# A change to a kernel

A Trainium2 kernel in raw Bass. Each change is traced through the code before it is run; then its result is given, and at the end why.

## The inputs

From the reference program:

~~~python
D_MODEL = 1024
BATCH = 1
SEQ = 256
DEPTH = 2
N_MIXERS = 2
D_FF = 2816
HG_HEADS = 8
HG_KEY = D_MODEL // HG_HEADS
HG_VAL = D_MODEL // HG_HEADS
HG_CHUNK = 64
FOX_HEADS = 16
FOX_HEAD_DIM = D_MODEL // FOX_HEADS
Q_BLOCK = 128
N_HG_LAYERS = (DEPTH + 1) // 2
N_FOX_LAYERS = DEPTH // 2
EPS = 1e-6
MASK_VALUE = -1e30
MIN_GATE = 1e-30
DEPTH_2 = 1
CHUNK = 64
SB_HEADS = 8
SB_HEAD_DIM = 64
SB_WIDTH = SB_HEADS * SB_HEAD_DIM
DA_HEADS = 4
DA_HEAD_DIM = 64
DA_V_DIM = 2 * DA_HEAD_DIM
DA_QK_WIDTH = DA_HEADS * 2 * DA_HEAD_DIM
DA_V_WIDTH = DA_HEADS * DA_V_DIM
N_SUB = 3
NEG = -1e30
IN_SIZES = (SB_WIDTH, SB_WIDTH, SB_WIDTH, DA_QK_WIDTH, DA_QK_WIDTH, DA_V_WIDTH, D_MODEL, D_MODEL)
IN_WIDTH = sum(IN_SIZES)
IN_SPLITS = tuple(int(v) for v in np.cumsum(IN_SIZES)[:-1])
_drawn_inputs = setup_inputs
def setup_inputs(seed=0):
    out = dict(first_inputs(seed))
    for name, value in second_inputs(seed + 1).items():
        if name != "x":
            out[name + "_2"] = value
    return out
def setup_inputs(seed=0):
    import zlib
    import numpy as np
    out = dict(_drawn_inputs(seed))
    spreads = {}
    factors = {'fox_q_norm_g': 7.245,
     'fox_k_norm_g': 8.0,
     'b_ada_2': 4.715,
     'da_lambda_q1_2': 40.574,
     'da_lambda_k1_2': 64.0,
     'da_lambda_q2_2': 2.96,
     'da_subln_2': 12.908}
    for name, (base, spread) in spreads.items():
        noise = np.random.default_rng([zlib.crc32(name.encode()), seed]).standard_normal(out[name].shape)
        drawn = base * np.exp(spread * noise) if base else spread * noise
        out[name] = __import__('jax').numpy.asarray(drawn.astype(out[name].dtype))
    for name, factor in factors.items():
        out[name] = (out[name] * factor).astype(out[name].dtype)
    return out
~~~

## The kernel

This version passes the check below. Parts that the changes do not touch are left out, as marked.

~~~python
import math
from contextlib import ExitStack
import numpy as np
import concourse.bass as bass
import concourse.mybir as mybir
from concourse.alu_op_type import AluOpType as ALU
F32 = mybir.dt.float32
F32R = mybir.dt.float32r
U8 = mybir.dt.uint8
ACT = mybir.ActivationFunctionType
AX_X = mybir.AxisListType.X
P = 128
T = 256
TILES = T // P
D = 1024
KD = D // P
F = 2816
FC = 256
NF = F // FC
COLS = 512
HALF = D // COLS
SLOT = 4 * COLS
SLOTS = 4
EPS = 1e-6
HG_H = 8
FOX_H, FOX_D = 16, 64
SB_H, SB_D = 8, 64
DA_H, DA_D, DA_V = 4, 64, 128
CHUNK = 64
LAMBDA_INIT = 0.8 - 0.6 * math.exp(-0.3 * 0)
# ... lines 31 to 34 left out
RESID = (0.5, 1.0, 0.5)
ADA_W = 3 * D
# ... lines 37 to 42 stand in the diff
LEVELS = (0, 64, 32, 16, 8, 4, 2, 1)
def shape_tables():
    i, j = np.arange(P)[:, None], np.arange(P)[None, :]
    t = {
        "ident": (i == j) * 1.0, "ones": np.ones((P, P)), "cum": (i <= j) * 1.0,
# ... lines 48 to 52 left out
    levels = []
    for h in LEVELS:
        same = (i // (2 * h) == j // (2 * h)) & (i % (2 * h) < h) & (j % (2 * h) >= h) if h else i == j
        levels.append(same)
    levels = np.concatenate(levels, axis=1).astype(np.float32)
# ... lines 58 to 60 left out
        for first, n, at in ((0, P, 0), (P, T, P)):
# ... lines 62 to 65 left out
    def __init__(self, kind, chunks, filled, seen, name, turned=None, norm=None):
        self.kind, self.chunks, self.filled = kind, chunks, tuple(filled)
        self.ffn, self.kept = seen["ffn"], seen["kept"]
        self.result = seen["result"]
        self.name, self.turned, self.norm = name, turned, norm
def plan():
    filled, stages = [0] * SLOTS, []
    seen = {"ffn": 0, "kept": 0, "result": 0}
    def add(kind, chunks, **more):
# ... lines 75 to 102 left out
        self.engine, self.sem, self.n = engine, sem, 0
# ... lines 104 to 113 left out
def build(nc, a, out):
# ... lines 115 to 117 left out
    with ctx:
        def sb(name, shape, dtype=F32):
            return ctx.enter_context(nc.sbuf_tensor(name, shape, dtype))
        def sem(name):
            return ctx.enter_context(nc.semaphore(name))
# ... lines 123 to 126 left out
        w_hi = sb("w_hi", [P, SLOTS, SLOT], F32R)
        w_lo = sb("w_lo", [P, SLOTS, SLOT], F32R)
        gate = sb("gate", [P, TILES, FC])
        hidden = sb("hidden", [P, TILES, FC])
        hT_hi = sb("hT_hi", [P, 2, T], F32R)
# ... lines 132 to 138 stand in the diff
        mod_gate = sb("mod_gate", [P, 3, KD])
        c_silu = sb("c_silu", [P, KD])
        lb = sb("lb", [P, 6, HG_H])
        small = sb("small", [P, 512])
# ... lines 143 to 149 stand in the diff
        ident = C["ident"]
        ROWS_A = 116
# ... lines 152 to 157 left out
        n_ss, n_std, n_rstd = small[:, 0:4], small[:, 4:8], small[:, 8:12]
        eps_col = small[:, 12:13]
# ... lines 160 to 166 stand in the diff
                                        for i in range(4))
        d_ss, d_std, d_rstd = (small[:, 464 + 8 * i:472 + 8 * i] for i in range(3))
        def region(at, *shape):
            n = math.prod(shape)
            r = arena[:, at:at + n]
# ... lines 172 to 183 left out
        hg_p = region(0, TILES, 4 * D)
        hg_g0, hg_g1 = region(0, 2048), region(4096, 2048)
        hg_qT, hg_kT, hg_b = region(8192, 2048), region(10240, 2048), region(12288, 2048)
# ... lines 187 to 199 stand in the diff
        tm_r = [0, 1536, 5120, 6656]
# ... lines 201 to 204 left out
        split_used = [sem(f"split_used{s}") for s in range(SLOTS)]
        x_loaded = [sem("x_loaded0"), sem("x_loaded1")]
        ident_loaded, rows_loaded, consts_loaded = sem("ident_loaded"), sem("rows_loaded"), sem("consts_loaded")
        levels_loaded = sem("levels_loaded")
        small_loaded = sem("small_loaded")
        cols_turned, cols_ready = sem("cols_turned"), sem("cols_ready")
        c_ready, eps_ready, lb_exp = sem("c_ready"), sem("eps_ready"), sem("lb_exp")
        lam_sum, lam_exp, lam_one, lam_wide, lam_ready = (sem(n) for n in (
            "lam_sum", "lam_exp", "lam_one", "lam_wide", "lam_ready"))
        zf_loaded, zf_rounded, zf_split = sem("zf_loaded"), sem("zf_rounded"), sem("zf_split")
        lb_diff, levels_ready = sem("lb_diff"), sem("levels_ready")
# ... lines 216 to 219 left out
        actT_hi_ready, actT_ready = sem("actT_hi_ready"), sem("actT_ready")
# ... lines 221 to 227 stand in the diff
        gates0_done = sem("gates0_done")
# ... lines 229 to 236 left out
            "hg_f", "hg_ln", "hg_kT_ready", "hg_b_ready", "hg_zeroed"))
# ... lines 238 to 245 stand in the diff
            "fx_scored", "fx_max", "fx_exp", "fx_pT", "fx_pT_act", "fx_pT_dve", "fx_pv", "fx_gate", "fx_o"))
# ... lines 247 to 269 left out
        def acc(half, t):
            return ps[:, HALF * t + half, :]
# ... lines 272 to 274 left out
        def result_done(engine, st, t):
            if t == 0:
                engine.wait_ge(result0_done, st.result + 1)
            else:
                engine.wait_ge(split_used[3], st.filled[3] + (2 if st.kind == "ffn" else 1))
# ... lines 280 to 288 left out
        def _(sp):
# ... lines 290 to 292 left out
            def up_weights(st, c):
                w_gate, w_up, _ = ffn_w[st.ffn]
                for half, (s, n) in enumerate((first_slot(st, c), (1, st.filled[1] + c))):
# ... lines 296 to 299 left out
                    nc.sync.dma_start(to[:, :, FC:COLS], w_up[:, ks, bass.ds(c * FC, FC)]).then_inc(raw_loaded[s], 16)
            def down_weights(st, c, s, fills):
                free(s, st.filled[s] + fills)
                rows = ffn_w[st.ffn][2].rearrange("(c k p) n -> p c k n", p=P, k=2)[:, bass.ds(c, 1), :, :]
                to = raw[:, s:s + 1, :].rearrange("p c (k n) -> p c k n", k=2)
                for k in range(2):
                    nc.sync.dma_start(to[:, :, k, :], rows[:, :, k, :]).then_inc(raw_loaded[s], 16)
            def proj_pair(st, i):
                for s in range(SLOTS):
# ... lines 309 to 311 left out
                    for part in range(2):
                        ks = slice(k + 2 * part, k + 2 * part + 2)
                        nc.sync.dma_start(to[:, 2 * part:2 * part + 2, :],
                                          proj_w[st.name][:, ks, bass.ds(c * COLS, COLS)]).then_inc(raw_loaded[s], 16)
# ... lines 316 to 348 left out
        @block.gpsimd
# ... lines 350 to 357 stand in the diff
                    .then_inc(lo_ready[s], 1)
# ... lines 359 to 364 stand in the diff
            pool.wait_ge(hg_kT_ready, 1)
            for n, h in enumerate(LEVELS[1:] + (P,)):
# ... lines 367 to 375 left out
            def ada_unit(piece, i, s):
# ... lines 377 to 383 left out
                nc.gpsimd.tensor_tensor(r[:, 0:4, :], r[:, 0:4, :], r[:, 4:8, :], ALU.add).then_inc(ada_by4, 1)
                pool.wait_ge(ada_by4, n + 1)
                nc.gpsimd.tensor_tensor(r[:, 0:2, :], r[:, 0:2, :], r[:, 2:4, :], ALU.add).then_inc(ada_by2, 1)
# ... lines 387 to 409 left out
        def _(pe):
            def three(to, hi, lo, whi, wlo, start, stop):
                nc.tensor.matmul(to, hi, whi, start=start, stop=False, skip_group_check=True)
                nc.tensor.matmul(to, hi, wlo, start=False, stop=False, skip_group_check=True)
                return nc.tensor.matmul(to, lo, whi, start=False, stop=stop, skip_group_check=True)
# ... lines 415 to 425 left out
            def tile_product(st, to, b, t, between=None):
                tok = slice(t * P, (t + 1) * P)
                for k in range(KD):
# ... lines 429 to 436 left out
                    if k % 4 == 3 and t == TILES - 1:
                        last.then_inc(split_used[s], 1)
# ... lines 439 to 450 left out
            def ffn(st):
                filled, n = st.filled, st.ffn * NF
                def up(c, s):
                    if s == 0 and positive(2 * (n + c)):
                        pe.wait_ge(hidden_ready, 2 * (n + c))
                    slot, fills = (1, filled[1] + c) if s else first_slot(st, c)
                    pe.wait_ge(lo_ready[slot], fills + 1)
                    for t in range(TILES):
                        for kk in range(4):
                            k = 4 * s + kk
                            w = slice(kk * COLS, (kk + 1) * COLS)
                            tok = slice(t * P, (t + 1) * P)
                            last = three(ps[:, UP_BANK + t, :], actT_hi[:, k, tok], actT_lo[:, k, tok],
                                         w_hi[:, slot, w], w_lo[:, slot, w], k == 0, k == KD - 1)
# ... lines 465 to 490 stand in the diff
                first_chunk(st, [ps[:, UP_BANK + t, :] for t in range(TILES)], up0_done)
# ... lines 492 to 494 left out
                turn_hidden(0)
                up(1, 1)
                down(0, True)
                with pe.Fori(2, NF - 1) as c:
                    up(c, 0)
                    turn_hidden(c - 1)
                    up(c, 1)
                    down(c - 1, False)
                up(NF - 1, 0)
# ... lines 504 to 519 stand in the diff
                filled = st.filled
                def chunk(i, b):
# ... lines 522 to 524 left out
                    for s in (2 * b, 2 * b + 1):
                        pe.wait_ge(lo_ready[s], filled[s] + i + 1)
                        for t in range(TILES):
                            tok = slice(t * P, (t + 1) * P)
# ... lines 529 to 535 left out
                        last.then_inc(split_used[s], 1)
# ... lines 537 to 543 left out
            def gate_part(st, b, half, t, to):
                s, n = 2 * b + half, st.chunks // 2
                tok = slice(t * P, (t + 1) * P)
# ... lines 547 to 551 left out
                if t == TILES - 1:
                    last.then_inc(split_used[s], 1)
# ... lines 554 to 559 left out
            def out_proj(st, src):
                turn_tile(st, src, 0)
                tile_product(st, acc(0, 0), 0, 0, lambda: turn_tile(st, src, 1))
                tile_product(st, acc(1, 0), 1, 0).then_inc(result0_done, 1)
# ... lines 564 to 580 left out
                    last = nc.tensor.matmul(ps[:, HT_BANK + k // 4, (k % 4) * P:(k % 4 + 1) * P], C["ones"],
                                            gate_diag[:, k, :], start=True, stop=True)
                last.then_inc(gate_wide, 1)
            def hgrn(st):
# ... lines 585 to 626 left out
                pe.wait_ge(hg_masked, len(LEVELS) + 1)
# ... lines 628 to 635 left out
            def fox(st):
# ... lines 637 to 639 left out
                pe.wait_ge(small_loaded, 16 * 5)
                for t in range(TILES):
                    to = ps[:, SMALL_BANK, t * FOX_H:(t + 1) * FOX_H]
# ... lines 643 to 654 stand in the diff
                for half in range(2):
                    gate_part(st, 1, half, 0, acc(1, 0))
                pe.wait_ge(fx_negc_ready, 1)
                for kind in (1, 0):
                    if kind == 0:
                        pe.wait_ge(fx_gate, 3)
                    for k in range(KD):
# ... lines 662 to 670 left out
                def score(g):
                    if g:
                        pe.wait_ge(fx_max, g)
# ... lines 674 to 680 stand in the diff
                            nc.tensor.matmul(to, fx_qT[rows, h // 2, qb * P:(qb + 1) * P], fx_kT[rows, h // 2, keys],
                                             start=True, stop=False, skip_group_check=True)
                            last = nc.tensor.matmul(to, sel, fx_negc[:, keys], start=False, stop=True,
                                                    skip_group_check=True)
                    last.then_inc(fx_scored, 1)
                def turn_p(g):
                    pe.wait_ge(fx_exp, 8 * (g + 1))
                    if g == 0:
# ... lines 689 to 718 left out
                for g in range(4):
                    turn_p(g)
                    if g + 2 < 4:
                        score(g + 2)
# ... lines 723 to 729 stand in the diff
                starts = (0, 512, 1536, 2048)
# ... lines 731 to 739 left out
                def sb_scores(j):
                    if j >= 2:
                        pe.wait_ge(sb_w, 2 * (j - 1))
                    for hh in range(2):
                        rows = slice(64 * hh, 64 * hh + 64)
# ... lines 745 to 772 left out
                def gates(n):
                    for _ in range(n):
                        b, half, t = parts.pop(0)
# ... lines 776 to 789 left out
                def da_scores(h):
# ... lines 791 to 793 left out
                    for sub in range(2):
                        rows = slice(64 * sub, 64 * sub + 64)
# ... lines 796 to 832 left out
            def branch(st):
                pe.wait_ge(yd_ready, 2)
                for s in range(SLOTS):
                    pe.wait_ge(lo_ready[s], st.filled[s] + 1)
                    for t in range(TILES):
                        tok = slice(t * P, (t + 1) * P)
# ... lines 839 to 867 left out
        def _(act):
            step = InOrder(act, act_step)
            def split_hi(s, n):
                act.wait_ge(raw_loaded[s], 32 * (n + 1))
                if positive(n):
                    act.wait_ge(split_used[s], n)
                nc.scalar.copy(w_hi[:, s, :], raw[:, s, :]).then_inc(hi_ready[s], 1)
            def turn(st, b):
                act.wait_ge(turned, 4 * st.turned + b + 1)
                src, ks, tok = turned_bank(b)
# ... lines 878 to 894 left out
            def norm(st, t):
# ... lines 896 to 902 left out
                nc.scalar.activation(n_std[:, t:t + 1], n_ss[:, t:t + 1], ACT.Sqrt, bias=eps_col, scale=1.0 / D).then_inc(stds, 1)
            def post(st, t):
                i = st.result - 6
                if i < 0:
                    return
                result_done(act, st, t)
                nc.scalar.activation(junk[:, t, :].rearrange("p (h n) -> p h n", h=HALF), ps[:, HALF * t:HALF * t + HALF, :],
                                     ACT.Square, accum_out=n_ss[:, 2 + t:3 + t]).then_inc(post_sq, 1)
                act.wait_ge(post_sq, 2 * i + t + 1)
                nc.scalar.activation(n_std[:, 2 + t:3 + t], n_ss[:, 2 + t:3 + t], ACT.Sqrt, bias=eps_col, scale=1.0 / D)\
                    .then_inc(post_std, 1)
            def load_sqrt():
                nc.scalar.activation(sqrt_col, eps_col, ACT.Sqrt).then_inc(sqrt_loaded, 1)
            def second_chunk(st):
# ... lines 917 to 927 stand in the diff
                    if b == 2:
# ... lines 929 to 941 left out
            def wide(st):
                if st.norm >= 6:
                    act.wait_ge(gate_wide, st.norm - 6 + 1)
                    act.wait_ge(ada_summed, ADA_N * 3)
                    nc.scalar.copy(gate_row.rearrange("p (h n) -> p h n", h=HALF), ps[:, HT_BANK:HT_BANK + 2, :])\
                        .then_inc(gate_row_ready, 1)
# ... lines 948 to 954 stand in the diff
                    nc.scalar.activation(gate[:, 0, :], ps[:, UP_BANK, 0:FC], ACT.Silu).then_inc(gate_ready, 1)
                    act.wait_ge(split_used[1], filled[1] + c + 1)
                    nc.scalar.activation(gate[:, 1, :], ps[:, UP_BANK + 1, 0:FC], ACT.Silu).then_inc(gate_ready, 1)
# ... lines 958 to 960 left out
                with act.Fori(1, NF - 1) as c:
                    split_hi(2, filled[2] + c - 1)
                    turned_hi(c - 1)
                    split_hi(0, filled[0] + c)
                    silu(c)
                    split_hi(1, filled[1] + c + 1)
                split_hi(2, filled[2] + NF - 2)
# ... lines 968 to 986 stand in the diff
                    for b in range(2):
                        for s in ((2, 3), (0, 1))[b]:
                            split_hi(s, filled[s] + i + b)
                        act.wait_ge(proj0_done, st.kept + 2 * i + b + 1)
                        nc.scalar.copy(keep[:, 0, bass.ds((2 * i + b) * COLS, COLS)], acc(b, 0)).then_inc(kept0, 1)
# ... lines 992 to 999 left out
            def gates(st, b, t, keep, func, bank, ready):
                if t == 0:
                    act.wait_ge(gates0_done, 2 * ("hg_in", "fox_in", "tm_in").index(st.name) + b + 1)
                else:
                    act.wait_ge(split_used[2 * b + 1], st.filled[2 * b + 1] + st.chunks // 2)
                at = (st.chunks - 2 + b) * COLS
                nc.scalar.activation(keep[:, t, at:at + COLS], bank(b, t), func).then_inc(ready, 1)
            def hgrn(st):
                for b in range(4):
                    act.wait_ge(hg_turned, b + 1)
                    nc.scalar.activation(hg_qT[:, b * COLS:(b + 1) * COLS], ps[:, b, :], ACT.Silu).then_inc(hg_q, 1)
# ... lines 1011 to 1022 left out
                for n in range(len(LEVELS)):
                    g = (hg_g0, hg_g1)[n % 2]
                    act.wait_ge(hg_diff, 2 * n + 2)
                    nc.scalar.activation(g, g, ACT.Exp).then_inc(hg_decay, 1)
# ... lines 1027 to 1039 left out
            def fox(st):
# ... lines 1041 to 1043 left out
                for t in range(TILES):
                    nc.scalar.activation(fx_sq[:, t, :], fx_p[:, t, 0:2 * D], ACT.Square).then_inc(fx_squared, 1)
                act.wait_ge(fx_z, 1)
# ... lines 1047 to 1052 stand in the diff
                    gates(st, b, t, fx_p, ACT.Sigmoid, acc, fx_gate)
                for b in range(4):
# ... lines 1055 to 1070 left out
                for g in range(4):
                    act.wait_ge(fx_pT, g + 1)
                    nc.scalar.copy(fx_s[g % 2][:, 0:COLS], ps[:, 3, :]).then_inc(fx_pT_act, 1)
# ... lines 1074 to 1078 left out
            def token_mixer(st):
# ... lines 1080 to 1093 left out
                def weights(j):
# ... lines 1095 to 1097 left out
                    nc.scalar.activation(diag, diag, ACT.Exp).then_inc(sb_w, 1)
                    nc.scalar.activation(w[:, :, P:T], ps[:, 2 * (j % 2):2 * (j % 2) + 2, P:T], ACT.Exp).then_inc(sb_w, 1)
# ... lines 1100 to 1126 left out
                for h in range(DA_H):
# ... lines 1128 to 1132 left out
                    nc.scalar.copy(region(tm_r[2 * (h % 2) + 1], P + T), ps[:, 6 + h % 2, 0:P + T]).then_inc(da_pT_ready, 1)
# ... lines 1134 to 1151 left out
            nc.scalar.dma_start(ident, a["consts"][:, 0:P]).then_inc(ident_loaded, 16)
# ... lines 1153 to 1160 left out
            for v in (a["fox_q_norm_g"], a["fox_k_norm_g"]):
                for i in range(2):
                    nc.scalar.dma_start(rows_a[at:at + 1, i * FOX_D:(i + 1) * FOX_D], v).then_inc(rows_loaded, 16)
# ... lines 1164 to 1172 stand in the diff
            act.wait_ge(eps_ready, 1)
            load_sqrt()
            after_out(None, stages[0])
            act.wait_ge(cols_ready, 1)
            nc.scalar.activation(c_silu[:, :], c_cols, ACT.Silu).then_inc(c_ready, 1)
# ... lines 1178 to 1184 stand in the diff
                nxt = following[id(st)]
                if st.kind == "ffn":
                    ffn(st)
# ... lines 1188 to 1208 left out
        def _(dve):
            step = InOrder(dve, dve_step)
            def split_lo(s, n):
                dve.wait_ge(hi_ready[s], n + 1)
                nc.vector.tensor_tensor(w_lo[:, s, :], raw[:, s, :], w_hi[:, s, :].bitcast(F32), ALU.subtract)\
                    .then_inc(lo_ready[s], 1)
            def turn(st, b):
                dve.wait_ge(actT_hi_ready, 4 * st.turned + b + 1)
                src, ks, tok = turned_bank(b)
                lo, hi = actT_lo[:, ks, tok], actT_hi[:, ks, tok].bitcast(F32)
# ... lines 1219 to 1263 left out
            def residual(st, t):
                if st.result < 6:
                    result_done(dve, st, t)
                    for half in range(HALF):
                        at = x[:, t, half * COLS:(half + 1) * COLS]
                        last = nc.vector.scalar_tensor_tensor(at, acc(half, t), 1.0 if st.kind == "out" else 0.5, at,
                                                              ALU.mult, ALU.add)
                        if half == 0:
                            step.mark(last)
                    step.wait()
                    last.then_inc(x_ready, 1)
                else:
                    dve.wait_ge(post_std, 2 * (st.result - 6) + t + 1)
                    step(nc.vector.reciprocal(n_rstd[:, 2 + t:3 + t], n_std[:, 2 + t:3 + t]))
                    for half in range(HALF):
                        at = slice(half * COLS, (half + 1) * COLS)
                        step.mark(nc.vector.scalar_tensor_tensor(xn[:, t, at], acc(half, t), n_rstd[:, 2 + t:3 + t],
                                                                 gate_row[:, at], ALU.mult, ALU.mult))
                    step.wait()
                    nc.vector.tensor_tensor(x[:, t, :], x[:, t, :], xn[:, t, :], ALU.add).then_inc(x_ready, 1)
            def second_chunk(st):
# ... lines 1285 to 1296 stand in the diff
                for b in range(1, 4):
# ... lines 1298 to 1313 left out
            def ffn(st):
                filled, n = st.filled, st.ffn * NF
                def turned_lo(c):
                    dve.wait_ge(hT_hi_ready, st.ffn * (NF - 1) + c + 1)
                    nc.vector.tensor_tensor(hT_lo[:, :, :], ps[:, HT_BANK, :].rearrange("p (f t) -> p f t", f=2),
                                            hT_hi[:, :, :].bitcast(F32), ALU.subtract).then_inc(hT_ready, 1)
                def product(c):
                    for t in range(TILES):
                        dve.wait_ge(gate_ready, 2 * (n + c) + t + 1)
                        nc.vector.tensor_tensor(hidden[:, t, :], gate[:, t, :], ps[:, UP_BANK + t, FC:COLS], ALU.mult)\
                            .then_inc(hidden_ready, 1)
# ... lines 1325 to 1327 left out
                with dve.Fori(1, NF - 1) as c:
                    split_lo(2, filled[2] + c - 1)
                    turned_lo(c - 1)
                    split_lo(0, filled[0] + c)
                    product(c)
                    split_lo(1, filled[1] + c + 1)
                split_lo(2, filled[2] + NF - 2)
# ... lines 1335 to 1349 stand in the diff
                    for b in range(2):
                        for s in ((2, 3), (0, 1))[b]:
                            split_lo(s, filled[s] + i + b)
                        dve.wait_ge(split_used[2 * b + 1], filled[2 * b + 1] + i + 1)
                        nc.vector.tensor_copy(keep[:, 1, bass.ds((2 * i + b) * COLS, COLS)], acc(b, 1)).then_inc(kept1, 1)
# ... lines 1355 to 1358 left out
            def hgrn(st):
                dve.wait_ge(consts_loaded, 16)
                dve.wait_ge(levels_ready, 1)
# ... lines 1362 to 1376 left out
                nc.vector.tensor_copy(small[:, 501:502], eps_col).then_inc(hg_kT_ready, 1)
# ... lines 1378 to 1381 left out
                    step.mark(nc.vector.tensor_tensor_scan(hg_b[:, at], C["ones"], hg_sc_flat[:, at], 0.0, ALU.mult, ALU.add))
                step.wait()
                nc.vector.tensor_copy(small[:, 502:503], eps_col).then_inc(hg_b_ready, 1)
                spans = LEVELS[1:] + (P,)
                def halves(r, h):
                    return r.rearrange("p (n two h) -> p n two h", two=2, h=h)
                def diffs(n):
# ... lines 1389 to 1396 left out
                    else:
                        nc.vector.tensor_tensor(g[:, :, 1, :], second, r, ALU.subtract).then_inc(hg_diff, 1)
                    nc.vector.tensor_tensor(g[:, :, 0, :], r, first, ALU.subtract).then_inc(hg_diff, 1)
# ... lines 1400 to 1403 left out
                def masked(n):
# ... lines 1405 to 1417 left out
                    nc.vector.tensor_copy(small[:, 503:504], eps_col).then_inc(hg_masked, 1)
# ... lines 1419 to 1430 left out
                for t in range(TILES):
                    dve.wait_ge(hg_sq, t + 1)
                    n = slice(t * HG_H, (t + 1) * HG_H)
                    nc.vector.tensor_reduce(h_ss[:, n], hg_g0[:, t * D:(t + 1) * D].rearrange("p (g n) -> p g n", n=P),
                                            AX_X, ALU.add).then_inc(hg_mean, 1)
# ... lines 1436 to 1450 left out
                split_lo(3, nxt.filled[3])
                for b in range(4):
                    turn(by_name["hg_out"], b)
            def fox(st):
# ... lines 1455 to 1467 stand in the diff
                    qk = fx_p[:, t, 0:2 * D].rearrange("p (g n) -> p g n", n=FOX_D)
                    nc.vector.tensor_tensor(qk, qk, f_rstd[:, 32 * t:32 * t + 32].unsqueeze(2).to_broadcast([P, 32, FOX_D]),
# ... lines 1470 to 1516 left out
                for t in range(TILES):
                    dve.wait_ge(fx_gate, 4)
                    o = fx_p[:, t, 2 * D:3 * D]
                    nc.vector.tensor_tensor(o, o, fx_p[:, t, 3 * D:4 * D], ALU.mult).then_inc(src_ready, 1)
                for b in range(4):
                    turn(by_name["fox_out"], b)
            def token_mixer(st):
# ... lines 1524 to 1586 left out
                nc.vector.tensor_reduce(d_ss, region(tm_r[2], 8, DA_V), AX_X, ALU.add).then_inc(yd_mean, 1)
# ... lines 1588 to 1594 left out
                for b in range(2):
                    dve.wait_ge(yd_hi, b + 1)
                    nc.vector.scalar_tensor_tensor(actT_lo[:, 4 + 2 * b:6 + 2 * b, :], ps[:, b, :].rearrange("p (k t) -> p k t", k=2),
                                                   subln_s_col, actT_hi[:, 4 + 2 * b:6 + 2 * b, :].bitcast(F32), ALU.mult,
                                                   ALU.subtract).then_inc(yd_ready, 1)
            def branch(st):
                dve.wait_ge(tm_gates, 2)
                for half in range(HALF):
                    for s in (2 * half, 2 * half + 1):
                        dve.wait_ge(split_used[s], st.filled[s] + 1)
# ... lines 1605 to 1631 left out
            nc.vector.tensor_tensor(lb[:, 0, :], lb_cols, lb_cols, ALU.subtract).then_inc(lb_diff, 1)
            dve.wait_ge(lb_exp, 1)
            step(nc.vector.reciprocal(lb[:, 2, :], lb[:, 1, :]))
            step(nc.vector.tensor_tensor(lb[:, 3, :], lb[:, 1, :], lb[:, 2, :], ALU.mult))
            step(nc.vector.tensor_tensor(lb[:, 4, :], lb[:, 3, :], lb[:, 3, :], ALU.subtract))
# ... lines 1637 to 1650 stand in the diff
                if st.kind == "ffn":
                    ffn(st)
# ... lines 1653 to 1683 left out
~~~

## The check

Each version is built for the chip and then run in the instruction-level simulator with its race detector on. The run must end, and the outputs must be finite and agree with the reference within bounds. A version can fail by a data race, a semaphore race, a deadlock, NaN or inf, wrong values, a read of memory that it has not written, or a refusal by the build. The simulator fills memory that was never written with NaN and refuses most reads of bytes that still belong to an earlier tile.

## Change 1, to the kernel above

~~~diff
--- before.py
+++ after.py
@@ -37,6 +37,7 @@
 ADA_U = 128
 ADA_N = ADA_W // ADA_U
 FOX_IN = 4 * D + FOX_H
+FOX_C = 32 + FOX_H
 TM_IN = 5120
 UP_BANK, HT_BANK, SMALL_BANK = 4, 6, 7
 CONSTS = ("ident", "ones", "cum", "neg_suffix", "neg_ones", "before", "before_add", "no_mask", "causal_add")
@@ -132,7 +133,6 @@
         hT_lo = sb("hT_lo", [P, 2, T], F32R)
         arena = sb("arena", [P, 17408])
         consts = sb("consts_sb", [P, len(CONSTS) * P])
-        levels = sb("levels_sb", [P, len(LEVELS) * P], U8)
         cols = sb("cols", [P, 192])
         modc = sb("modc", [P, 3, 3, KD])
         mod_scale = sb("mod_scale", [P, 3, KD])
@@ -143,7 +143,9 @@
         zf_raw = sb("zf_raw", [P, KD, FOX_H])
         zf_hi = sb("zf_hi", [P, KD, FOX_H], F32R)
         zf_lo = sb("zf_lo", [P, KD, FOX_H], F32R)
-        one_row = sb("one_row", [1, 328])
+        one_row = sb("one_row", [1, FOX_H + 8])
+        hT_last_hi = sb("hT_last_hi", [P, 2, P], F32R)
+        hT_last_lo = sb("hT_last_lo", [P, 2, P], F32R)
         ps = ctx.enter_context(nc.psum_tensor("ps", [P, 8, COLS], F32))
         C = {n: consts[:, i * P:(i + 1) * P] for i, n in enumerate(CONSTS)}
         causal_wide = consts[:, 7 * P:9 * P]
@@ -160,7 +162,8 @@
         lam_col, neg_lam_col, q_g8_col, subln_s_col = (small[:, 13 + i:14 + i] for i in range(4))
         sqrt_col = small[:, 17:18]
         f_ss, f_std, f_rstd = small[:, 32:96], small[:, 96:160], small[:, 160:224]
-        f_e, f_lf = (small[:, 224 + 32 * i:256 + 32 * i].rearrange("p (t h) -> p t h", t=2) for i in range(2))
+        f_e = small[:, 224:256].rearrange("p (t h) -> p t h", t=2)
+        f_lf = small[:, 256:256 + 2 * FOX_C].rearrange("p (t h) -> p t h", t=2)
         f_nmax, f_sum, f_rinv, f_max = (small[:, 32 + 32 * i:64 + 32 * i] for i in range(4))
         h_ss, h_std, h_rstd = (small[:, 352 + 16 * i:368 + 16 * i] for i in range(3))
         d_max, d_nmax, d_sum, d_rinv = (small[:, 400 + 16 * i:416 + 16 * i].rearrange("p (h n) -> p h n", h=DA_H)
@@ -187,13 +190,18 @@
         hg_sc = region(14336, TILES, HG_H, P)
         hg_sc_flat = region(14336, 2048)
         levels_raw = region(14336, len(LEVELS) * P)
+        levels = hidden.rearrange("p t f -> p (t f)")[:, 0:len(LEVELS) * P // 4].bitcast(U8)
+        lam_row = arena[0:1, 8192:8192 + 4 * SB_D]
+        fox_b = one_row[0:1, 0:FOX_H]
+        lam_one_col, lam_sums, lam_exps = (one_row[0:1, FOX_H + a:FOX_H + b] for a, b in ((0, 1), (1, 3), (3, 5)))
         hg_cross = region(16384, HG_H, P)
         hg_o = region(4096, TILES, D)
         fx_p = region(0, TILES, 4 * D)
         fx_sq = region(8192, TILES, 2 * D)
         fx_qT, fx_kT = region(8192, KD, T), region(10240, KD, T)
         fx_s = [region(0, 1536), region(4096, 1536)]
-        fx_negc = gate[0:FOX_H, 0, :]
+        fx_negc = hT_lo[0:FOX_C, 0, :]
+        fx_pick = hT_lo[0:FOX_C, 1, 0:FOX_H]
         tm_p = region(0, TILES, TM_IN)
         tm_qaT, tm_kaT, tm_qdT, tm_kdT = (region(10240 + 1024 * i, 4, T) for i in range(4))
         tm_bias = region(14336, DA_H, P + T)
@@ -221,7 +229,7 @@
         up0_done = sem("up0_done")
         gate_ready, hidden_ready = sem("gate_ready"), sem("hidden_ready")
         hT_turned, hT_hi_ready, hT_ready = sem("hT_turned"), sem("hT_hi_ready"), sem("hT_ready")
-        hT0_used, hT_last_hi, hT_last_ready = sem("hT0_used"), sem("hT_last_hi"), sem("hT_last_ready")
+        hT_last_rounded, hT_last_ready = sem("hT_last_rounded"), sem("hT_last_ready")
         result0_done = sem("result0_done")
         proj0_done = sem("proj0_done")
         kept0, kept1 = sem("kept0"), sem("kept1")
@@ -238,8 +246,8 @@
         hg_diff, hg_decay, hg_kmul, hg_qmul, hg_scored, hg_masked = (sem(n) for n in (
             "hg_diff", "hg_decay", "hg_kmul", "hg_qmul", "hg_scored", "hg_masked"))
         hg_out, hg_sq, hg_mean, hg_std, hg_gate = (sem(n) for n in ("hg_out", "hg_sq", "hg_mean", "hg_std", "hg_gate"))
-        fx_z, fx_sp, fx_lf, fx_c, fx_negc_ready = (sem(n) for n in (
-            "fx_z", "fx_sp", "fx_lf", "fx_c", "fx_negc_ready"))
+        fx_z, fx_sp, fx_lf, fx_c, fx_negc_hi, fx_negc_ready = (sem(n) for n in (
+            "fx_z", "fx_sp", "fx_lf", "fx_c", "fx_negc_hi", "fx_negc_ready"))
         fx_squared, fx_mean, fx_std, fx_normed, fx_turned, fx_qT_ready, fx_kT_ready = (sem(n) for n in (
             "fx_squared", "fx_mean", "fx_std", "fx_normed", "fx_turned", "fx_qT_ready", "fx_kT_ready"))
         fx_scored, fx_max, fx_exp, fx_pT, fx_pT_act, fx_pT_dve, fx_pv, fx_gate, fx_o = (sem(n) for n in (
@@ -350,8 +358,6 @@
         def _(pool):
             step = InOrder(pool, pool_step)
             nc.gpsimd.memset(eps_col, EPS).then_inc(eps_ready, 1)
-            pool.wait_ge(levels_loaded, 16)
-            nc.gpsimd.tensor_copy(levels[:, :], levels_raw).then_inc(levels_ready, 1)
             def split_lo(s, n):
                 pool.wait_ge(hi_ready[s], n + 1)
                 nc.gpsimd.tensor_tensor(w_lo[:, s, :], raw[:, s, :], w_hi[:, s, :].bitcast(F32), ALU.subtract)\
@@ -359,6 +365,9 @@
             def split_gate_weights(st):
                 for s in (2, 3):
                     split_lo(s, st.filled[s] + st.chunks // 2 - 1)
+            pool.wait_ge(levels_loaded, 16)
+            pool.wait_ge(hT_turned, NF + 1)
+            nc.gpsimd.tensor_copy(levels, levels_raw).then_inc(levels_ready, 1)
             split_gate_weights(by_name["hg_in"])
             pool.wait_ge(hg_b_ready, 1)
             nc.gpsimd.memset(hg_sc_flat, 0.0).then_inc(hg_zeroed, 1)
@@ -465,26 +474,31 @@
                         if s == 1 and t == 0:
                             last.then_inc(up0_done, 1)
                     last.then_inc(split_used[slot], 1)
-                def turn_hidden(c, halves=[ps[:, HT_BANK, f * T:(f + 1) * T] for f in range(2)]):
+                def turn_hidden(c):
                     pe.wait_ge(hidden_ready, 2 * (n + c + 1))
                     for f in range(2):
                         for t in range(TILES):
-                            last = nc.tensor.transpose(halves[f][:, t * P:(t + 1) * P],
+                            last = nc.tensor.transpose(ps[:, HT_BANK, f * T + t * P:f * T + (t + 1) * P],
                                                        hidden[:, t, f * P:(f + 1) * P], ident)
+                    last.then_inc(hT_turned, 1)
+                def turn_hidden_tile(c, t):
+                    pe.wait_ge(hidden_ready, 2 * (n + c) + t + 1)
+                    for f in range(2):
+                        last = nc.tensor.transpose(ps[:, HT_BANK + t, f * P:(f + 1) * P], hidden[:, t, f * P:(f + 1) * P],
+                                                   ident)
                     last.then_inc(hT_turned, 1)
                 def down(c, start):
                     pe.wait_ge(hT_ready, st.ffn * (NF - 1) + c + 1)
                     pe.wait_ge(lo_ready[2], filled[2] + c + 1)
                     for f in range(2):
-                        last = down_half(2, f, start)
+                        for t in range(TILES):
+                            last = down_half(2, f, t, start and f == 0)
                     last.then_inc(split_used[2], 1)
-                def down_half(s, f, start, tiles=range(TILES), stop=False):
-                    for t in tiles:
-                        tok = slice(t * P, (t + 1) * P)
-                        for half in range(HALF):
-                            w = slice(f * D + half * COLS, f * D + (half + 1) * COLS)
-                            last = three(acc(half, t), hT_hi[:, f, tok], hT_lo[:, f, tok], w_hi[:, s, w],
-                                         w_lo[:, s, w], start and f == 0, stop)
+                def down_half(s, f, t, start=False, stop=False, hi=hT_hi, lo=hT_lo, at=0):
+                    tok = slice((t - at) * P, (t - at + 1) * P)
+                    for half in range(HALF):
+                        w = slice(f * D + half * COLS, f * D + (half + 1) * COLS)
+                        last = three(acc(half, t), hi[:, f, tok], lo[:, f, tok], w_hi[:, s, w], w_lo[:, s, w], start, stop)
                     return last
                 if n:
                     pe.wait_ge(hidden_ready, 2 * n)
@@ -504,16 +518,19 @@
                 turn_hidden(NF - 2)
                 up(NF - 1, 1)
                 pe.wait_ge(hT_ready, (st.ffn + 1) * (NF - 1))
+                turn_hidden_tile(NF - 1, 0)
                 pe.wait_ge(lo_ready[2], filled[2] + NF - 1)
-                down_half(2, 0, False).then_inc(hT0_used, 1)
-                turn_hidden(NF - 1, [ps[:, HT_BANK + f, 0:T] for f in range(2)])
-                down_half(2, 1, False).then_inc(split_used[2], 1)
                 pe.wait_ge(lo_ready[3], filled[3] + 2)
                 for t in range(TILES):
                     for f in range(2):
-                        if t == 0:
-                            pe.wait_ge(hT_last_ready, 2 * st.ffn + f + 1)
-                        last = down_half(3, f, False, (t,), f == 1)
+                        last = down_half(2, f, t)
+                    if t == 0:
+                        turn_hidden_tile(NF - 1, 1)
+                    else:
+                        last.then_inc(split_used[2], 1)
+                    pe.wait_ge(hT_last_ready, 2 * st.ffn + t + 1)
+                    for f in range(2):
+                        last = down_half(3, f, t, stop=f == 1, hi=hT_last_hi, lo=hT_last_lo, at=t)
                     last.then_inc(split_used[3] if t else result0_done, 1)
                 turn_next(st, 0)
             def proj(st):
@@ -643,12 +660,12 @@
                     tok = slice(t * P, (t + 1) * P)
                     for k in range(KD):
                         three(to, actT_hi[:, k, tok], actT_lo[:, k, tok], zf_hi[:, k, :], zf_lo[:, k, :], k == 0, False)
-                    last = nc.tensor.matmul(to, C["ones"][0:1, :], one_row[0:1, 0:FOX_H], start=False, stop=True,
+                    last = nc.tensor.matmul(to, C["ones"][0:1, :], fox_b, start=False, stop=True,
                                             skip_group_check=True)
                 last.then_inc(fx_z, 1)
                 gate_chunk(st, 0)
-                pe.wait_ge(fx_lf, 1)
-                to = ps[0:FOX_H, HT_BANK, 0:T]
+                pe.wait_ge(fx_lf, 3)
+                to = ps[0:FOX_C, HT_BANK, 0:T]
                 nc.tensor.matmul(to[:, 0:P], f_lf[:, 0, :], C["cum"], start=True, stop=True)
                 nc.tensor.matmul(to[:, P:T], f_lf[:, 0, :], C["ones"], start=True, stop=False)
                 nc.tensor.matmul(to[:, P:T], f_lf[:, 1, :], C["cum"], start=False, stop=True).then_inc(fx_c, 1)
@@ -674,7 +691,7 @@
                     for hh in range(4):
                         h = fox_head(g, hh)
                         rows = slice(64 * (h % 2), 64 * (h % 2) + 64)
-                        sel = ident[0:FOX_H, h:h + 1].to_broadcast([FOX_H, P])
+                        sel = fx_pick[:, h:h + 1].to_broadcast([FOX_C, P])
                         for qb, to in ((0, ps[:, 0, hh * P:(hh + 1) * P]),
                                        (1, ps[:, 1 + hh // 2, (hh % 2) * T:(hh % 2 + 1) * T])):
                             keys = slice(0, (qb + 1) * P)
@@ -723,7 +740,7 @@
                     weigh(g)
             def token_mixer(st):
                 pe.wait_ge(lam_one, 1)
-                nc.tensor.matmul(ps[:, SMALL_BANK, 0:1], C["ones"][0:1, :], one_row[0:1, 320:321], start=True, stop=True)\
+                nc.tensor.matmul(ps[:, SMALL_BANK, 0:1], C["ones"][0:1, :], lam_one_col, start=True, stop=True)\
                     .then_inc(lam_wide, 1)
                 wait_kept(st)
                 pe.wait_ge(lam_ready, 1)
@@ -917,11 +934,12 @@
                 if st.kind == "ffn":
                     split_hi(3, st.filled[3])
             def after_ffn(st, nxt):
-                for t in range(TILES):
-                    post(st, t)
+                post(st, 0)
                 if nxt is None:
+                    post(st, 1)
                     return
                 norm(nxt, 0)
+                post(st, 1)
                 turn(nxt, 0)
                 norm(nxt, 1)
                 for b in range(1, 4):
@@ -948,7 +966,7 @@
             def ffn(st):
                 filled, n = st.filled, st.ffn * NF
                 def turned_hi(c):
-                    act.wait_ge(hT_turned, n + c + 1)
+                    act.wait_ge(hT_turned, st.ffn * (NF + 1) + c + 1)
                     nc.scalar.copy(hT_hi[:, :, :], ps[:, HT_BANK, :].rearrange("p (f t) -> p f t", f=2)).then_inc(hT_hi_ready, 1)
                 def silu(c):
                     act.wait_ge(up0_done, n + c + 1)
@@ -968,19 +986,19 @@
                 turned_hi(NF - 2)
                 split_hi(3, filled[3] + 1)
                 silu(NF - 1)
+                def last_hi(t):
+                    act.wait_ge(hT_turned, st.ffn * (NF + 1) + NF + t)
+                    if t:
+                        act.wait_ge(result0_done, st.result + 1)
+                    nc.scalar.copy(hT_last_hi[:, :, :], ps[:, HT_BANK + t, 0:2 * P].rearrange("p (f t) -> p f t", f=2))\
+                        .then_inc(hT_last_rounded, 1)
+                last_hi(0)
                 nxt = following[id(st)]
                 if nxt is not None:
                     split_hi(0, nxt.filled[0])
+                    split_hi(1, nxt.filled[1])
                 load_sqrt()
-                act.wait_ge(hT_turned, n + NF)
-                for f in range(2):
-                    if f == 0:
-                        act.wait_ge(hT0_used, st.ffn + 1)
-                    else:
-                        act.wait_ge(split_used[2], filled[2] + NF - 1)
-                    nc.scalar.copy(hT_hi[:, f, :], ps[:, HT_BANK + f, 0:T]).then_inc(hT_last_hi, 1)
-                if nxt is not None:
-                    split_hi(1, nxt.filled[1])
+                last_hi(1)
             def proj(st, keep):
                 filled = st.filled
                 def pair(i):
@@ -1047,6 +1065,10 @@
                 step(nc.scalar.activation(f_e, ps[:, SMALL_BANK, 0:2 * FOX_H].rearrange("p (t h) -> p t h", t=2), ACT.Abs))
                 step(nc.scalar.activation(f_e, f_e, ACT.Exp, scale=-1.0))
                 nc.scalar.activation(f_e, f_e, ACT.Ln, bias=1.0).then_inc(fx_sp, 1)
+                step(nc.scalar.copy(fx_pick, ident[0:FOX_C, 0:FOX_H]))
+                step(nc.scalar.copy(fx_pick[32:FOX_C, :], ident[32:FOX_C, 32:FOX_C]))
+                act.wait_ge(fx_c, 1)
+                nc.scalar.mul(fx_negc, ps[0:FOX_C, HT_BANK, 0:T], -1.0).then_inc(fx_negc_hi, 1)
                 act.wait_ge(fx_mean, 2)
                 nc.scalar.activation(f_std, f_ss, ACT.Sqrt, bias=eps_col, scale=1.0 / FOX_D).then_inc(fx_std, 1)
                 for b, t in ((0, 0), (0, 1), (1, 0)):
@@ -1164,9 +1186,9 @@
                 at += 1
             nc.scalar.dma_start(rows_a[at:at + 1, :], a["da_subln_2"]).then_inc(rows_loaded, 16)
             nc.scalar.dma_start(rows_b[0:72, :], a["b_ada_2"].rearrange("l (k p) -> (l k) p", p=P)).then_inc(rows_loaded, 16)
-            nc.scalar.dma_start(one_row[0:1, 0:FOX_H], a["fox_b_f"]).then_inc(small_loaded, 16)
+            nc.scalar.dma_start(fox_b, a["fox_b_f"]).then_inc(small_loaded, 16)
             for i, v in enumerate(("q1", "k1", "q2", "k2")):
-                nc.scalar.dma_start(one_row[0:1, 64 + 64 * i:128 + 64 * i], a[f"da_lambda_{v}_2"]).then_inc(small_loaded, 16)
+                nc.scalar.dma_start(lam_row[:, DA_D * i:DA_D * (i + 1)], a[f"da_lambda_{v}_2"]).then_inc(small_loaded, 16)
             nc.scalar.dma_start(zf_raw[:, :, :], tiled(a["fox_w_in"][0])[:, :, 4 * D:FOX_IN]).then_inc(zf_loaded, 16)
             nc.scalar.dma_start(consts[:, P:], a["consts"][:, P:]).then_inc(consts_loaded, 16)
             nc.scalar.dma_start(levels_raw, a["levels"]).then_inc(levels_loaded, 16)
@@ -1178,7 +1200,7 @@
             act.wait_ge(lb_diff, 1)
             nc.scalar.activation(lb[:, 1, :], lb[:, 0, :], ACT.Exp).then_inc(lb_exp, 1)
             act.wait_ge(lam_sum, 2)
-            nc.scalar.activation(one_row[0:1, 323:325], one_row[0:1, 321:323], ACT.Exp).then_inc(lam_exp, 1)
+            nc.scalar.activation(lam_exps, lam_sums, ACT.Exp).then_inc(lam_exp, 1)
             act.wait_ge(zf_loaded, 16)
             nc.scalar.copy(zf_hi[:, :, :], zf_raw[:, :, :]).then_inc(zf_rounded, 1)
             for st in stages:
@@ -1285,12 +1307,17 @@
                 if st.kind == "ffn":
                     split_lo(3, st.filled[3])
             def after_ffn(st, nxt):
+                if st.result < 6:
+                    residual(st, 0)
+                    last_lo(st, 1)
+                else:
+                    last_lo(st, 1)
+                    residual(st, 0)
                 if nxt is None:
-                    residual(st, 0)
                     residual(st, 1)
                     return
-                residual(st, 0)
                 norm(nxt, 0)
+                split_lo(1, nxt.filled[1])
                 residual(st, 1)
                 turn(nxt, 0)
                 norm(nxt, 1)
@@ -1335,15 +1362,14 @@
                 turned_lo(NF - 2)
                 split_lo(3, filled[3] + 1)
                 product(NF - 1)
+                last_lo(st, 0)
                 nxt = following[id(st)]
                 if nxt is not None:
                     split_lo(0, nxt.filled[0])
-                for f in range(2):
-                    dve.wait_ge(hT_last_hi, 2 * st.ffn + f + 1)
-                    nc.vector.tensor_tensor(hT_lo[:, f, :], ps[:, HT_BANK + f, 0:T], hT_hi[:, f, :].bitcast(F32),
-                                            ALU.subtract).then_inc(hT_last_ready, 1)
-                if nxt is not None:
-                    split_lo(1, nxt.filled[1])
+            def last_lo(st, t):
+                dve.wait_ge(hT_last_rounded, 2 * st.ffn + t + 1)
+                nc.vector.tensor_tensor(hT_last_lo[:, :, :], ps[:, HT_BANK + t, 0:2 * P].rearrange("p (f t) -> p f t", f=2),
+                                        hT_last_hi[:, :, :].bitcast(F32), ALU.subtract).then_inc(hT_last_ready, 1)
             def proj(st, keep):
                 filled = st.filled
                 def pair(i):
@@ -1455,13 +1481,18 @@
                 dve.wait_ge(fx_z, 1)
                 z = ps[:, SMALL_BANK, 0:2 * FOX_H].rearrange("p (t h) -> p t h", t=2)
                 dve.wait_ge(fx_sp, 1)
-                nc.vector.scalar_tensor_tensor(f_lf, z, 0.0, f_e, ALU.min, ALU.subtract).then_inc(fx_lf, 1)
+                nc.vector.memset(f_lf[:, :, FOX_H:32], 0.0).then_inc(fx_lf, 1)
+                for at in (0, 32):
+                    nc.vector.scalar_tensor_tensor(f_lf[:, :, at:at + FOX_H], z, 0.0, f_e, ALU.min, ALU.subtract)\
+                        .then_inc(fx_lf, 1)
                 for t in range(TILES):
                     dve.wait_ge(fx_squared, t + 1)
                     nc.vector.tensor_reduce(f_ss[:, 32 * t:32 * t + 32], fx_sq[:, t, :].rearrange("p (g n) -> p g n", n=FOX_D),
                                             AX_X, ALU.add).then_inc(fx_mean, 1)
-                dve.wait_ge(fx_c, 1)
-                nc.vector.tensor_scalar(fx_negc, ps[0:FOX_H, HT_BANK, 0:T], -1.0, None, ALU.mult).then_inc(fx_negc_ready, 1)
+                dve.wait_ge(fx_negc_hi, 1)
+                rest = fx_negc[32:FOX_C, :]
+                nc.vector.scalar_tensor_tensor(rest, ps[32:FOX_C, HT_BANK, 0:T], -1.0, rest.bitcast(F32), ALU.mult,
+                                               ALU.subtract).then_inc(fx_negc_ready, 1)
                 dve.wait_ge(fx_std, 1)
                 step(nc.vector.reciprocal(f_rstd, f_std))
                 for t in range(TILES):
@@ -1637,14 +1668,13 @@
             step(nc.vector.tensor_scalar(lb[:, 5, :], lb[:, 4, :], -1.0, 1.0, ALU.mult, ALU.add))
             dve.wait_ge(small_loaded, 16 * 5)
             for i in range(2):
-                q = one_row[0:1, 64 + 128 * i:128 + 128 * i]
-                k = one_row[0:1, 128 + 128 * i:192 + 128 * i]
-                nc.vector.tensor_tensor_reduce(q, q, k, 1.0, 0.0, ALU.mult, ALU.add, one_row[0:1, 321 + i:322 + i])\
+                q, k = (lam_row[:, DA_D * n:DA_D * (n + 1)] for n in (2 * i, 2 * i + 1))
+                nc.vector.tensor_tensor_reduce(q, q, k, 1.0, 0.0, ALU.mult, ALU.add, lam_sums[:, i:i + 1])\
                     .then_inc(lam_sum, 1)
             dve.wait_ge(zf_rounded, 1)
             nc.vector.tensor_tensor(zf_lo[:, :, :], zf_raw[:, :, :], zf_hi[:, :, :].bitcast(F32), ALU.subtract).then_inc(zf_split, 1)
             dve.wait_ge(lam_exp, 1)
-            nc.vector.scalar_tensor_tensor(one_row[0:1, 320:321], one_row[0:1, 323:324], LAMBDA_INIT, one_row[0:1, 324:325],
+            nc.vector.scalar_tensor_tensor(lam_one_col, lam_exps[:, 0:1], LAMBDA_INIT, lam_exps[:, 1:2],
                                            ALU.add, ALU.subtract).then_inc(lam_one, 1)
             for st in stages:
                 nxt = following[id(st)]
~~~

### Trace

1. Hunks in order.
 - FOX_C = 48 is added. `levels_sb` (1024 B) goes, and `one_row` shrinks from 328 to 24 floats. `hT_last_hi/lo` (1024 B each) are new.
 - f_lf widens to small[256:352].
 - `levels` becomes a U8 view of `hidden`, and `lam_row` sits at arena 8192. `fox_b`, `lam_one_col`, `lam_sums` and `lam_exps` are slices of one_row.
 - fx_negc and fx_pick move into hT_lo.
 - Semaphores: hT0_used goes, hT_last_rounded replaces the old hT_last_hi, and fx_negc_hi is new.
 - Pool: the levels copy waits for hT_turned.
 - PE: the FFN tail works by token tile. Fox uses 48 rows.
 - ACT and DVE: the tail, after_ffn and the fox bias are reordered. Lambda names change.

2. Space and names. SBUF changes by -1024 - 1216 + 2048 = -192 B per partition, so it fits. f_lf ends at 256 + 96 = 352, where h_ss starts. one_row needs 16 + 5 = 21 of 24 columns. `for a, b in ((0, 1), ...)` lives in a generator, so the parameter `a` survives for the later `a["..."]`. `hT_last_hi` now names only a tensor, and the semaphore uses are renamed in both engines.

3. FFN tail counts. With NF = 11, turn_hidden runs for c = 0 to 9 (10 increments) and turn_hidden_tile runs twice, so each FFN adds 12 to hT_turned. turned_hi waits `st.ffn * (NF + 1) + c + 1`: 1 for c = 0, 6 for c = 5, 10 for c = 9, and 13 for the second FFN's c = 0. last_hi waits 12·ffn + 11 + t, so 11 for tile 0 and 12 for tile 1. These agree.

4. Tail on PE, first FFN. Can tile 0's transpose overwrite bank 6 while it is being read? PE waits `hT_ready, (st.ffn + 1) * (NF - 1)` = 10 first. DVE's tenth turned_lo supplies it, itself after ACT's turned_hi(9). Bank 6 is free.
 hidden_ready for tile 0 is 2·10 + 0 + 1 = 21, and for tile 1 it is 22; product(10) gives both in order. Tile 1 goes to bank 7, while ACT and DVE read tile 0 in bank 6. The PSUM page's rule about two engines in one bank and quadrant is respected.

5. Accumulation. down runs f then t with `start and f == 0`, so each of banks 0 to 3 gets start once, at chunk 0, f = 0. In the tail no start is set; `stop=f == 1` falls on slot 3. For t = 1, `at=t` makes tok 0:128, matching the 128-column hT_last buffers. Each tile takes slot 2 with f = 0, 1 (chunk 9) and then slot 3 with f = 0, 1 (chunk 10). No term is lost.

6. Reuse of hT_last_hi. Does ACT overwrite it for tile 1 under PE's tile 0 matmuls? last_hi(1) waits `result0_done, st.result + 1`, which the last tile 0 matmul increments. The TensorE page states that matmuls complete in program order, so earlier reads are done. DVE's read of tile 0's hi precedes hT_last_ready = 1, which PE awaited before those matmuls. hT_last_lo is covered through hT_last_rounded = 2. For the next FFN, hT_turned = 23 comes from PE after its wait for hT_last_ready = 2. The buffers are ordered both ways.

7. Deadlock in the tail. ACT: last_hi(0), split_hi(0), split_hi(1), load_sqrt, last_hi(1). The next fill of slot 1 needs split_used[1], given by up(10, 1), and raw slot 1, free once DVE has done split_lo for its tenth refill. Neither depends on last_hi(1). The SP order is left out.
 DVE, result < 6: residual(0) waits result0_done, which PE reaches with hT_last_ready = 1 alone; then last_lo(1) releases PE's tile 1. For result ≥ 6, last_lo(1) comes first, and residual(0) then waits for post_std from ACT's post(0), issued after last_hi(1). No cycle.

8. after_ffn. ACT: post(0), norm(nxt, 0), post(1). DVE: residual(0), norm(nxt, 0), split_lo(1), residual(1). ACT's norm 0 needs x_ready from residual(0), which needs only post(0). DVE's norm 0 needs ACT's norm 0. residual(1) needs post_std 2i + 2, from post(1). hi_ready[1] was raised inside ffn. post_sq targets 2i + 1 and 2i + 2 keep their order. With nxt None both engines finish both tiles. This chain drains.

9. Levels in hidden. 8·128 / 4 = 256 floats become 1024 U8 columns, of hidden's 512 floats. Pool waits hT_turned ≥ 12, which is the first FFN's last transpose, so hidden has been read in full. An FFN stands before the first mixer; plan()'s body is left out. Does that FFN need Pool? Its visible splits are ACT's and DVE's; split_gate_weights for hg_in stays behind the copy as before. The mask users sit after DVE's `levels_ready` wait, and DVE itself writes hidden next. levels_raw now stays longer at 14336 to 15360. hg_p stops at 8192, hg_b stops at 14336, and the Pool memset of hg_sc_flat follows the copy. DVE waits levels_ready at hgrn's start. No printed writer gets in between.

10. lam_row. Four DMAs write 256 floats of partition 0 at arena 8192, and DVE waits small_loaded = 80 for all five small loads. ACT waits lam_sum = 2 before its stages, so hg_qT at 8192 is written later. fox_b keeps its writer before PE's 80. The startup regions in lines 172 to 183 are left out, so other early users of 8192 cannot be checked.

11. Fox bias. DVE increments fx_lf three times: the memset of columns 16 to 31, then copies of log f at 0 and 32. PE waits 3, so all 48 columns of both tiles are written. The scalar_tensor_tensor has one PSUM input, z. The product yields rows 0 to 15 c, 16 to 31 zero, and 32 to 47 c again. The second `start=True` in bank 6 clears bits, not the finished columns 0:P, as the PSUM page describes.
 ACT writes all 48 rows of fx_negc as rounded -c. DVE then overwrites rows 32 to 47 with (-c) - hi, after fx_negc_hi. fx_pick has ones at (h, h) and (32 + h, h), zeros elsewhere: ident[0:48, 0:16], then the square ident[32:48, 32:48]. The K = 48 matmul adds hi + lo. Both operands are F32R and written as F32R; all partition starts are 0 or 32.

12. Ordering there. The fx_pick copies go through step before fx_negc_hi; PE waits fx_negc_ready before any score. ACT's wait for fx_c needs fx_lf (after fx_sp, already issued) and gate_chunk 0, whose printed follow-up wait `fx_gate, 3` comes later. DVE has issued fx_mean before fx_negc_hi, so fx_std follows. Bank 6 is read by ACT, then DVE, then released by fx_negc_ready. hT_lo's next writer is a later FFN's turned_lo, behind PE's hT_turned. Nothing hangs.

13. Weighing. No fault is found in the printed lines. The riskiest access is ACT's second write of hT_last_hi, closed by `act.wait_ge(result0_done, st.result + 1)`; next is levels over hidden, closed by `pool.wait_ge(hT_turned, NF + 1)`. The residual risk is in unseen arena regions and the U8 view. The forecast is a pass.

Verdict before the run: it passes the check (chance of passing: 81 in 100).

### Result

The version failed with a data race.

~~~text
PsumBankConflict: PSUM bank conflict (core 0): PE WRITE(ps) and the earlier PE WRITE(ps) both use PSUM bank 0, partitions 0-31, and nothing orders them: the earlier instruction is PE instruction #3812 and engine PE is only synchronized with PE instructions through #3787. PSUM collision: two Tensor Engine matmuls from different row tiles (stationary operands at SBUF partitions 64 and 0, tiling mode 64x128) write the same PSUM bank quadrant (partitions 0-127 and 0-127) without ordering. The PE array runs different row tiles of one tiling mode concurrently; on trn2 this is NRT error 1004 (PSUM_COLLISION) at 4 or more fp32 columns per matmul and silently wrong sums at 1-2 columns.
Prior Instruction I-3441 :  PE Matmult wait:S[fx_max]>=1 out=[dt.float32@ps_set:[[4096, 128], [1, 128]]] in=[dt.float32@arena_set+1124352:[[17408, 64], [1, 128]], dt.float32@arena_set+1122304:[[17408, 64], [1, 128]]] start_tensor_calc=True stop_tensor_calc=False tile_size=(64, 128) tile_position=(64, 0) 
Current Instruction I-3442 :  PE Matmult out=[dt.float32@ps_set:[[4096, 128], [1, 128]]] in=[dt.float32r@hT_lo_set:[[512, 48], [1, 128]], dt.float32r@hT_lo_set+257:[[512, 48], [0, 128]]] start_tensor_calc=False stop_tensor_calc=True tile_size=(64, 128) tile_position=(0, 0) 
~~~

## Trying a fix

The message names two PE writes of bank 0: I-3441, a q·k matmul on SBUF partitions 64 to 127 with tile_position (64, 0), and I-3442, its bias matmul on 48 partitions of hT_lo at (0, 0). Both have tile_size (64, 128), so they are different row tiles of one mode and queue order does not order them. `FOX_C = 32 + FOX_H` set it off: the old bias had 16 rows, which likely took a 32-row tile and another mode. The repair must keep the bias out of the 64-row mode for heads of both parities. Placing the low parts at partition 64 gives K = 80, a full-height tile, in one matmul. f_lf then needs 160 columns and would run past 352 into h_ss, so it moves to gate, which fx_negc vacated.

~~~diff
--- before.py
+++ after.py
@@ -38,5 +38,5 @@
 ADA_N = ADA_W // ADA_U
 FOX_IN = 4 * D + FOX_H
-FOX_C = 32 + FOX_H
+FOX_C = 64 + FOX_H
 TM_IN = 5120
 UP_BANK, HT_BANK, SMALL_BANK = 4, 6, 7
@@ -164,5 +164,5 @@
         f_ss, f_std, f_rstd = small[:, 32:96], small[:, 96:160], small[:, 160:224]
         f_e = small[:, 224:256].rearrange("p (t h) -> p t h", t=2)
-        f_lf = small[:, 256:256 + 2 * FOX_C].rearrange("p (t h) -> p t h", t=2)
+        f_lf = gate[:, :, 0:FOX_C]
         f_nmax, f_sum, f_rinv, f_max = (small[:, 32 + 32 * i:64 + 32 * i] for i in range(4))
         h_ss, h_std, h_rstd = (small[:, 352 + 16 * i:368 + 16 * i] for i in range(3))
@@ -1067,5 +1067,5 @@
                 nc.scalar.activation(f_e, f_e, ACT.Ln, bias=1.0).then_inc(fx_sp, 1)
                 step(nc.scalar.copy(fx_pick, ident[0:FOX_C, 0:FOX_H]))
-                step(nc.scalar.copy(fx_pick[32:FOX_C, :], ident[32:FOX_C, 32:FOX_C]))
+                step(nc.scalar.copy(fx_pick[64:FOX_C, :], ident[64:FOX_C, 64:FOX_C]))
                 act.wait_ge(fx_c, 1)
                 nc.scalar.mul(fx_negc, ps[0:FOX_C, HT_BANK, 0:T], -1.0).then_inc(fx_negc_hi, 1)
@@ -1482,6 +1482,6 @@
                 z = ps[:, SMALL_BANK, 0:2 * FOX_H].rearrange("p (t h) -> p t h", t=2)
                 dve.wait_ge(fx_sp, 1)
-                nc.vector.memset(f_lf[:, :, FOX_H:32], 0.0).then_inc(fx_lf, 1)
-                for at in (0, 32):
+                nc.vector.memset(f_lf[:, :, FOX_H:64], 0.0).then_inc(fx_lf, 1)
+                for at in (0, 64):
                     nc.vector.scalar_tensor_tensor(f_lf[:, :, at:at + FOX_H], z, 0.0, f_e, ALU.min, ALU.subtract)\
                         .then_inc(fx_lf, 1)
@@ -1491,6 +1491,6 @@
                                             AX_X, ALU.add).then_inc(fx_mean, 1)
                 dve.wait_ge(fx_negc_hi, 1)
-                rest = fx_negc[32:FOX_C, :]
-                nc.vector.scalar_tensor_tensor(rest, ps[32:FOX_C, HT_BANK, 0:T], -1.0, rest.bitcast(F32), ALU.mult,
+                rest = fx_negc[64:FOX_C, :]
+                nc.vector.scalar_tensor_tensor(rest, ps[64:FOX_C, HT_BANK, 0:T], -1.0, rest.bitcast(F32), ALU.mult,
                                                ALU.subtract).then_inc(fx_negc_ready, 1)
                 dve.wait_ge(fx_std, 1)
~~~

With K = 80 the bias needs the whole array height, so it no longer shares the 64-row mode with q·k at partition 64 or 0. Rows 16 to 63 are zero in both operands, and fx_lf still reaches 3. No SBUF is added. Risks are a left-out user of gate during fox, another rule of the check on mode changes, and a second fault that this early stop hid in the mixer or the later FFNs. A pass is the likelier outcome. Chance of passing: 80 in 100.

The patched version passed the check.

The run bears out the forecast: no second fault appeared, and moving `f_lf` to `gate` was accepted. The patch cures the fault and keeps the bias as one matmul, giving up no part of the change; it was not run on a chip. "The repair must keep the bias out of the 64-row mode" is too strong: that mode is safe where both matmuls sit in one row tile, as even heads already had it.

## Why change 1 failed

The deciding rule is in the message and the PSUM page: different row tiles of one tiling mode run concurrently and must not write one bank × quadrant without an ordering between them. In the passing kernel `ident[0:FOX_H, ...]` has 16 rows, likely a 32-row tile and so another mode; no printed message shows that size. By the PSUM page a chip is harmed too: 128 fp32 columns raise error 1004; that was not run.

The trace in hindsight. Step 11 is where the fault was missed. It closed the bias with "The K = 48 matmul adds hi + lo" and "all partition starts are 0 or 32". The second holds for the bias operands but not for the group: `rows = slice(64 * (h % 2), 64 * (h % 2) + 64)` starts the neighbouring q·k matmul at 64 for odd heads. The step checked the arithmetic and the operand types, but did not compare the row tiles of the two matmuls that share `to`, or ask whether queue order is enough between them.

Step 13's "No fault is found in the printed lines" missed a fault whose two matmuls are both printed, and it ranked other accesses as riskiest. The recounted numbers of steps 2 and 3 hold: -192 B, and 12 increments of `hT_turned` per FFN. The patched version keeps both.

To carry over. When a change alters the contraction rows or the start partition of a matmul, compare start partition and tile size with the other matmuls writing that bank and quadrant: equal tile sizes, rows and columns both, at different row positions collide on TensorE without a wait or an explicit drain.
